# A change to a kernel

A Trainium2 kernel in raw Bass. Each change is traced through the code before it is run; then its result is given, and at the end why.

## The inputs

From the reference program:

~~~python
D_MODEL = 2048
BATCH = 1
SEQ = 256
DEPTH = 1
NH_MLSTM = 4
DQK_MLSTM = 128
DV_MLSTM = 256
MLSTM_CHUNK = 128
GATE_SOFTCAP = 15.0
NH_MOBA = 8
DH_MOBA = 128
MOBA_BLOCK = 256
MOBA_TOPK = 3
MOBA_Q_CHUNK = 64
D_FF = 4 * D_MODEL
EPS = 1e-6
W_MLSTM = NH_MLSTM * DV_MLSTM
W_MOBA = NH_MOBA * DH_MOBA
IN_SIZES = (NH_MLSTM * DQK_MLSTM, NH_MLSTM * DQK_MLSTM, W_MLSTM, W_MLSTM, 2 * NH_MLSTM,
            W_MOBA, W_MOBA, W_MOBA, 2 * D_MODEL)
IN_COLS = int(sum(IN_SIZES))
IN_SPLITS = tuple(int(s) for s in np.cumsum(IN_SIZES)[:-1])
kernel_name = "hybrid_mlstm_moba_gated_block"
_drawn_inputs = setup_inputs
def setup_inputs(seed: int = 0) -> dict:
    key = jax.random.key(seed)
    ks = jax.random.split(key, 16)
    def nrm(k, shape, scale):
        return jax.random.normal(k, shape, jnp.float32) * scale
    gate_offset = jnp.concatenate([jnp.zeros((NH_MLSTM,), jnp.float32), 3.0 * jnp.ones((NH_MLSTM,), jnp.float32)])
    return {
        "x": nrm(ks[0], (BATCH, SEQ, D_MODEL), 1.0),
        "norm_mix": 1.0 + nrm(ks[1], (DEPTH, D_MODEL), 0.02),
        "w_in": nrm(ks[2], (DEPTH, D_MODEL, IN_COLS), D_MODEL ** -0.5),
        "b_if": gate_offset + nrm(ks[3], (DEPTH, 2 * NH_MLSTM), 0.1),
        "norm_h_mlstm": 1.0 + nrm(ks[4], (DEPTH, W_MLSTM), 0.02),
        "norm_q_moba": 1.0 + nrm(ks[5], (DEPTH, DH_MOBA), 0.02),
        "norm_k_moba": 1.0 + nrm(ks[6], (DEPTH, DH_MOBA), 0.02),
        "w_branch_a": nrm(ks[7], (DEPTH, W_MLSTM, D_MODEL), W_MLSTM ** -0.5),
        "w_branch_b": nrm(ks[8], (DEPTH, W_MOBA, D_MODEL), W_MOBA ** -0.5),
        "w_out": nrm(ks[9], (DEPTH, D_MODEL, D_MODEL), D_MODEL ** -0.5),
        "norm_mlp": 1.0 + nrm(ks[10], (DEPTH, D_MODEL), 0.02),
        "w_up": nrm(ks[11], (DEPTH, D_MODEL, D_FF), D_MODEL ** -0.5),
        "w_down": nrm(ks[12], (DEPTH, D_FF, D_MODEL), D_FF ** -0.5),
    }
def setup_inputs(seed=0):
    import zlib
    import numpy as np
    out = dict(_drawn_inputs(seed))
    spreads = {}
    factors = {'norm_mix': 3.754,
     'norm_h_mlstm': 8.0,
     'norm_q_moba': 8.0,
     'norm_k_moba': 8.0,
     'norm_mlp': 3.283}
    for name, (base, spread) in spreads.items():
        noise = np.random.default_rng([zlib.crc32(name.encode()), seed]).standard_normal(out[name].shape)
        drawn = base * np.exp(spread * noise) if base else spread * noise
        out[name] = __import__('jax').numpy.asarray(drawn.astype(out[name].dtype))
    for name, factor in factors.items():
        out[name] = (out[name] * factor).astype(out[name].dtype)
    return out
~~~

## The kernel

This version passes the check below. Parts that the changes do not touch are left out, as marked.

~~~python
from contextlib import ExitStack
import concourse.bass as bass
from concourse import mybir
P = 128
S, D, FF = 256, 2048, 8192
M = S // P
NA, DK, DV = 4, 128, 256
NB, DH = 8, 128
L = 128
CAP = 15.0
EPS = 1e-6
N = 512
KT = D // P
KL = 4
KH = 2
RAW = 4
RING = 4
IF = 2 * NA
# ... lines 19 to 25 stand in the diff
B_OUT = B_BRANCH + 3 * NN
B_UP = B_OUT + NN
FB = 16
# ... lines 29 to 31 left out
F32R = mybir.dt.float32r
I32 = mybir.dt.int32
ALU = mybir.AluOpType
# ... lines 35 to 41 stand in the diff
def p_mlstm(h):
    return 80 + 4 * h
def p_sv(h):
    return 94 + 3 * h
P_HA = 112
VW = DV + 2
OA = NA * VW
def build(nc, x, norm_mix, w_in, b_if, norm_h, norm_q, norm_k, w_a, w_b, w_out, norm_mlp, w_up, w_down, out):
    w_in_t = w_in[0].rearrange("(t p) n -> p t n", p=P)
# ... lines 51 to 56 left out
    out_t = out[0].rearrange("(m p) n -> p m n", p=P)
    with ExitStack() as ctx:
        def sb(name, shape, dt=F32):
# ... lines 60 to 68 stand in the diff
            pass
        merged = sb("merged", [P, 16, 2, S], F32R)
        qTb = attn[:, 0:2048].rearrange("p (h t) -> p h t", h=NB)
# ... lines 72 to 76 left out
        rows = sb("rows", [P, M, OA + NA * DV])
        va = rows[:, :, 0:OA].rearrange("p m (h c) -> p m h c", c=VW)
        oa = rows[:, :, OA:OA + NA * DV]
        qTa = sb("qTa", [P, NA, S])
        kTa = sb("kTa", [P, NA, S])
        gate = sb("gate", [P, 2, M, N])
        gate_f = gate[:, :, :, :].rearrange("p a m n -> p (a m n)")
        sq = gate_f[:, 0:1024]
# ... lines 85 to 90 left out
        probT_f = probT[:, :, :].rearrange("p b c -> p (b c)")
        ident = sb("ident", [P, P])
        dist = sb("dist", [P, 384])
# ... lines 94 to 100 stand in the diff
        g_col = sb("g_col", [P, 42])
# ... lines 102 to 110 stand in the diff
        x_ss = sb("x_ss", [P, M])
        rstd = sb("rstd", [P, M])
        low = sb("low", [P, 2, M])
# ... lines 114 to 120 stand in the diff
        lw_r = gate_f[0:NA, 1024 + 3 * S:1024 + 3 * S + L]
        m1 = sb("m1", [NA, 1])
        ones_r = sb("ones_r", [NA, L])
# ... lines 124 to 133 left out
        ps = ctx.enter_context(nc.psum_tensor("ps", [P, 8, 512], F32))
        def banks(a, b):
            return ps[:, a:b, :].rearrange("p b c -> p (b c)")
        landed = [sem(f"landed{i}") for i in range(RAW)]
# ... lines 138 to 152 stand in the diff
        st_made, arg_made, e_made, wt_made, sv_made, num_kept, den_kept, hr_in, hr_made, ha_made, ha_turned, ha_hi, \
            ha_lo = (sem(s) for s in ("st_made", "arg_made", "e_made", "wt_made", "sv_made", "num_kept", "den_kept",
                                      "hr_in", "hr_made", "ha_made", "ha_turned", "ha_hi", "ha_lo"))
        mg_made, mg_turned, mg_hi, mg_lo = (sem(s) for s in ("mg_made", "mg_turned", "mg_hi", "mg_lo"))
        xr_landed, x2_summed, x2_turned, x2_hi, x2_lo = (
            sem(s) for s in ("xr_landed", "x2_summed", "x2_turned", "x2_hi", "x2_lo"))
        up_kept, up_read, up_squared, up_hi, up_lo_made = (
            sem(s) for s in ("up_kept", "up_read", "up_squared", "up_hi", "up_lo_made"))
        down_m0 = sem("down_m0")
        down_read, stored = sem("down_read"), sem("stored")
        dve_step, pool_step = sem("dve_step"), sem("pool_step")
# ... lines 164 to 167 left out
        def _(sp):
            def load(blk, k, src):
                if not isinstance(blk, int) or blk >= 1:
# ... lines 171 to 177 stand in the diff
                sp.dma_start(rows[:, :, c], x_t[:, :, c]).then_inc(x_landed[k], 16)
                if k == 0:
                    sp.dma_start(raw[:, 0, 0:KH, :], w_in_t[:, 0:KH, first]).then_inc(first_landed, 16)
                if k == 1:
                    sp.dma_start(raw[:, 0, KH:KL, :], w_in_t[:, KH:KL, first]).then_inc(landed[0], 16)
                if k in (3, 5, 7):
# ... lines 184 to 190 stand in the diff
                    for k in range(4):
                        load(blk + g, k, w_in_t[:, KL * k:KL * k + KL, bass.ds(G_COL + D * g + N * n, N)])
                for k in range(4):
                    w = w_b_t if k < 2 else w_a_t
                    load(blk + 2, k, w[:, KL * (k % 2):KL * (k % 2) + KL, bass.ds(N * n, N)])
            branch_loads(0)
            sp.wait_ge(ha_turned, 1)
            sp.dma_start(rows[:, :, 0:D], x_t).then_inc(xr_landed, 16)
            with sp.Fori(1, NN) as n:
                branch_loads(n)
            with sp.Fori(0, NN) as n:
                for k in range(4):
                    load(B_OUT + n, k, w_out_t[:, KL * k:KL * k + KL, bass.ds(N * n, N)])
# ... lines 204 to 211 left out
            for n in range(NN):
                for m in range(M):
                    sp.wait_ge(down_read, M * (NN + n) + m + 1)
                    sp.dma_start(out_t[:, m, N * n:N * n + N], rows[:, m, N * n:N * n + N]).then_inc(stored, 16)
            sp.wait_ge(stored, 16 * NN * M)
        @block.gpsimd
        def _(pool):
            steps = [0]
            def link(ins):
                steps[0] += 1
                ins.then_inc(pool_step, 1)
                pool.wait_ge(pool_step, steps[0])
            link(pool.memset(ident[:, :], 0.0))
            pool.affine_select(out=ident[:, :], in_=ident[:, :], compare_op=ALU.not_equal, fill=1.0, base=0,
                               pattern=[[-1, P]], channel_multiplier=1).then_inc(c_pool, 1)
# ... lines 227 to 244 stand in the diff
            link(pool.tensor_copy(dist[:, :], dist_i[:, :]))
            for c in (0, 256):
                last = pool.affine_select(out=dist[:, c:c + P], in_=dist[:, c:c + P], compare_op=ALU.is_ge, fill=FAR,
                                          base=0, pattern=[[-1, P]], channel_multiplier=1)
            last.then_inc(c_pool, 1)
            def inverse_rms(out_ap, sum_ap, count, done):
                link(pool.tensor_scalar(sum_ap, sum_ap, 1.0 / count, EPS, ALU.mult, ALU.add))
# ... lines 252 to 254 left out
            inverse_rms(rstd[:, :], x_ss[:, :], D, rstd_made)
            pool.wait_ge(x_turned, 8)
            pool.memset(va[:, :, :, DV:VW], 1.0).then_inc(ones_made, 1)
# ... lines 258 to 266 left out
        def _(act):
            act.dma_start(mix_rows[:, :], norm_mix[0].rearrange("(t p) -> t p", p=P)).then_inc(mix_landed, 16)
            def load_constants():
                act.dma_start(g_rows[0:16, :], norm_mlp[0].rearrange("(t p) -> t p", p=P)).then_inc(c_landed, 16)
                act.dma_start(g_rows[16:24, :], norm_h[0].rearrange("(t p) -> t p", p=P)).then_inc(c_landed, 16)
                act.dma_start(g_rows[24:25, :], norm_q).then_inc(c_landed, 16)
# ... lines 273 to 279 stand in the diff
                else:
# ... lines 281 to 292 stand in the diff
                h = 2 * (g - 8)
                for m in range(M):
                    last = act.activation(va[:, m, h:h + 2, 0:DV],
                                          ps[:, 2 * (g % 2) + m, :].rearrange("p (h c) -> p h c", c=DV), ACT.Copy,
                                          scale=rstd[:, m:m + 1])
                last.then_inc(kept[g % 2], 1)
            def squares(b):
                act.wait_ge(w_used, 8 * b + 8)
# ... lines 301 to 308 stand in the diff
                act.wait_ge(low_made, h + 1)
                if h >= 2:
                    act.wait_ge(p_turned, h - 1)
                act.activation(prob[:, h % 2, 0:128], prob[:, h % 2, 0:128], ACT.Exp, scale=-1.0,
                               bias=low[:, h % 2, 0:1], accum_out=psum_p[:, h % 2, 0:1])
                act.activation(prob[:, h % 2, 128:384], prob[:, h % 2, 128:384], ACT.Exp, scale=-1.0,
                               bias=low[:, h % 2, 1:2], accum_out=psum_p[:, h % 2, 1:2]).then_inc(p_made, 1)
            def exps_mlstm(h):
# ... lines 317 to 319 left out
                act.activation(diag, diag, ACT.Exp, scale=-1.0)
                act.activation(e[:, 128:256], ps[:, 4, 128:256], ACT.Exp, scale=-1.0,
                               bias=cols[:, 2, h:h + 1]).then_inc(e_made, 1)
            def jobs(H):
                if H in (9, 11):
                    m = (H - 9) // 2
                    for q in range(8):
                        act.wait_ge(x_landed[q], 16)
                    if m == 1:
# ... lines 329 to 353 stand in the diff
                        continue
                    if b == 0:
# ... lines 356 to 362 left out
                    elif b < 6:
                        keep_rows(b, vb[:, :, N * (b - 4):N * (b - 4) + N])
                    elif b < 10:
                        keep_va(b)
                    else:
                        keep_rows(b, oa[:, :, N * (b - 10):N * (b - 10) + N], ACT.Sigmoid)
                for i in range(4):
                    if H == 8 * i + 17:
                        act.wait_ge(qk_turned, i + 1)
# ... lines 372 to 378 stand in the diff
                        act.wait_ge(qk_turned, 5 + i)
                        dst = qTa if i < 2 else kTa
                        act.activation(dst[:, 2 * (i % 2):2 * (i % 2) + 2, :],
                                       ps[:, 7, :].rearrange("p (h t) -> p h t", h=2), ACT.Copy,
                                       scale=DK ** -0.5 if i < 2 else 1.0).then_inc(qk_kept, 1)
                for h in range(NB):
                    if H == p_moba(h) + 6:
                        exps_moba(h)
                    if H == p_moba(h) + 12:
# ... lines 388 to 390 left out
                        act.activation(probT[:, h % 2, :], ps[:, 5, 0:384], ACT.Copy).then_inc(pt_kept, 1)
                    if H == p_moba(h) + 18:
                        act.wait_ge(hb_made, h + 1)
                        act.activation(branch[:, NB + h, 0, :], ps[:, 6, 0:S], ACT.Copy).then_inc(hb_hi, 1)
# ... lines 395 to 412 left out
            def keep_gate(n, a):
                if not isinstance(n, int):
                    act.wait_ge((mg_turned, mg_made)[a], n)
                act.wait_ge(w_used, 8 * (B_BRANCH + 3 * n + a) + 8)
                for m in range(M):
                    last = act.activation(gate[:, a, m, :], ps[:, 2 * a + m, :], ACT.Sigmoid, scale=rstd[:, m:m + 1])
                last.then_inc(kept[a], 1)
            def merged_hi(n):
                act.wait_ge(mg_turned, n + 1)
                act.activation(merged[:, bass.ds(4 * n, 4), 0, :], banks(4, 6).rearrange("p (t c) -> p t c", t=4),
                               ACT.Copy).then_inc(mg_hi, 1)
            act.wait_ge(c_pool, 1)
            act.activation(warm[:, :], ident[:, 0:1], ACT.Copy)
            act.wait_ge(g_kept, 1)
            for k in range(8):
                if k == 1:
                    load_constants()
                act.wait_ge(x_turned, k + 1)
                for t in range(2 * k, 2 * k + 2):
# ... lines 432 to 439 stand in the diff
                split_hi(H // 8, H % 8)
            for H in range(hn(0) + 8, hn(1) + 8):
                jobs(H)
# ... lines 443 to 458 left out
            for H in range(8 * B_OUT + 8, 8 * B_UP + 12):
                for i in range(NN):
                    if H == 8 * (B_OUT + i) + 13:
                        act.wait_ge(kept[i % 2], 15 + i // 2)
# ... lines 463 to 468 left out
                    if H == 8 * (B_OUT + i) + 14:
                        act.wait_ge(x2_turned, i + 1)
                        b0 = 4 if i < 3 else 0
                        for t in range(4):
                            last = act.activation(xT[:, 4 * i + t, 0, :],
                                                  ps[:, b0 + t // 2, S * (t % 2):S * (t % 2) + S], ACT.Copy,
                                                  scale=g_col[:, G_MLP + 4 * i + t:G_MLP + 4 * i + t + 1])
# ... lines 476 to 478 left out
            for f in range(2):
                blk0 = B_UP + FB * f
                for half in range(2):
                    feat = feats[half]
                    with act.Fori(0, 2) as jj:
                        for u in range(2):
                            j = 4 * half + 2 * jj + u
                            q0 = 4 * ((u + 1) % 2)
                            act.wait_ge(w_used, 8 * (blk0 + j) + 8)
                            act.activation(up_lo, ps[:, q0:q0 + 4, S:2 * S], ACT.Copy).then_inc(up_kept, 1)
                            for i in range(12, 20):
                                if i == 14:
                                    act.wait_ge(up_squared, 8 * f + j + 1)
                                    act.activation(feat[:, bass.ds(4 * (2 * jj + u), 4), 0, :], up_sq,
                                                   ACT.Copy).then_inc(up_hi, 1)
# ... lines 494 to 501 left out
        def _(dve):
            steps = [0]
            def link(ins):
                steps[0] += 1
                ins.then_inc(dve_step, 1)
# ... lines 507 to 514 stand in the diff
                        out=dst[:, t, 1, :], in0=ps[:, b0 + i // 2, S * (i % 2):S * (i % 2) + S],
                        scalar=g_col[:, gain + i:gain + i + 1], in1=dst[:, t, 0, :].bitcast(F32),
                        op0=ALU.mult, op1=ALU.subtract)
                return last
            def turn_blocks(dst, src, first, last, done=None):
                dst = dst.rearrange("p (t m c) -> p m t c", m=M, c=P)
                src = src.rearrange("p m (t c) -> p m t c", c=P)
                for block in range(first, last):
                    r, q = 32 * (block // 4), 32 * (block % 4)
                    turned = dve.transpose(dst[q:q + 32, :, :, r:r + 32], src[r:r + 32, :, :, q:q + 32])
                if done is not None:
                    turned.then_inc(done, 1)
            def if_rows():
                lo, hi = slice(0, L), slice(L, 2 * L)
                link(dve.scalar_tensor_tensor(out=lf[:, :], in0=gi[:, 1, :], scalar=0.0, in1=t_l[:, :],
                                              op0=ALU.min, op1=ALU.subtract))
                for c in (lo, hi):
                    link(dve.tensor_tensor_scan(bcum[:, c], ones_r[:, :], lf[:, c], 0.0, ALU.mult, ALU.add))
                link(dve.tensor_tensor(a_r[:, :], gi[:, 0, :], bcum[:, :], ALU.subtract))
            def if_max_rows():
                lo, hi = slice(0, L), slice(L, 2 * L)
                link(dve.tensor_tensor_scan(g_r[:, lo], a_r[:, lo], a_r[:, lo], 0.0, ALU.max, ALU.max))
                link(dve.tensor_scalar(lw_r[:, :], a_r[:, lo], bcum[:, L - 1:L], None, ALU.add))
                link(dve.tensor_tensor(m1[:, :], bcum[:, L - 1:L], g_r[:, L - 1:L], ALU.add))
                link(dve.tensor_tensor_scan(g_r[:, hi], a_r[:, hi], a_r[:, hi], m1[:, 0:1], ALU.max, ALU.max))
                link(dve.tensor_copy(g_parts[0:NA, :], g_r[:, :]))
                dve.tensor_tensor(g_parts[32:32 + NA, :], g_r[:, :], g_parts[0:NA, :].bitcast(F32), ALU.subtract)
                dve.tensor_tensor(m_r[:, :], bcum[:, :], g_r[:, :], ALU.add).then_inc(if_dve, 1)
            def jobs(H):
                if H == 8:
                    dve.wait_ge(g_turned, 2)
# ... lines 546 to 556 stand in the diff
                        dve.wait_ge(kept[i % 2], i // 2 + 1)
                        dve.wait_ge(rms_made, i + 1)
                        dve.tensor_tensor(n3, n3, rms[:, :].unsqueeze(2).to_broadcast([P, 8, DH]),
                                          ALU.mult).then_inc(nat_scaled, 1)
# ... lines 561 to 572 stand in the diff
                    if H == 62 + 5 * i:
                        b = 6 + i // 2
# ... lines 575 to 610 stand in the diff
                    pr = prob[:, h % 2, :]
                    if H == p_moba(h) + 5:
                        dve.wait_ge(sc_made, h + 1)
                        if h == 0:
                            dve.wait_ge(c_pool, 2)
# ... lines 616 to 618 left out
                        link(dve.scalar_tensor_tensor(out=pr, in0=dist[:, :], scalar=2.0 ** (-8.0 * (h + 1) / NB),
                                                      in1=ps[:, 4, 0:384], op0=ALU.mult, op1=ALU.subtract))
# ... lines 621 to 628 left out
                    if H == p_moba(h) + 18:
                        dve.wait_ge(hb_hi, h + 1)
                        dve.tensor_tensor(branch[:, NB + h, 1, :], ps[:, 6, 0:S], branch[:, NB + h, 0, :].bitcast(F32),
                                          ALU.subtract).then_inc(hb_lo, 1)
                for h in range(NA):
                    e = e_t[:, h % 2, :]
                    if H == p_mlstm(h) + 5:
                        dve.wait_ge(st_made, h + 1)
                        dve.scalar_tensor_tensor(out=e[:, 0:128], in0=ps[:, 4, 0:128], scalar=cols[:, 0, h:h + 1],
                                                 in1=late[:, :], op0=ALU.subtract, op1=ALU.max)
                        dve.scalar_tensor_tensor(out=e[:, 256:384], in0=ps[:, 4, 128:256], scalar=cols[:, 1, h:h + 1],
                                                 in1=late[:, :], op0=ALU.subtract, op1=ALU.max).then_inc(arg_made, 1)
# ... lines 641 to 643 left out
                    if H == p_sv(h) + 5:
                        dve.wait_ge(num_kept, h + 1)
# ... lines 646 to 652 stand in the diff
                    link(dve.tensor_tensor(den[:, :, :], den[:, :, :], floor[:, :, :], ALU.max))
                    link(dve.reciprocal(den_r[:, :, :], den[:, :, :]))
                    link(dve.tensor_tensor(num_ss[:, :, :], num_ss[:, :, :], den_r[:, :, :], ALU.mult))
                    dve.tensor_tensor(num_ss[:, :, :], num_ss[:, :, :], den_r[:, :, :], ALU.mult).then_inc(hr_in, 1)
                if H == p_sv(NA - 1) + 8:
                    dve.wait_ge(hr_made, 1)
                    link(dve.tensor_tensor(h_fac[:, :, :], h_rms[:, :, :], den_r[:, :, :], ALU.mult))
# ... lines 660 to 665 left out
                if H == P_HA + 5:
                    dve.wait_ge(ha_hi, 1)
                    turned_lo(branch, range(8), 4, G_H).then_inc(ha_lo, 1)
            def gated_b(n):
                dve.wait_ge(w_used, 8 * (B_BRANCH + 3 * n) + 20)
                dve.wait_ge(kept[1], 7 + 2 * n)
                for m in range(M):
                    last = dve.tensor_tensor(gate[:, 1, m, :], gate[:, 1, m, :], ps[:, m, :], ALU.mult)
                last.then_inc(kept[0], 1)
            def gated_a(n):
                dve.wait_ge(w_used, 8 * (B_BRANCH + 3 * n) + 24)
                for m in range(M):
                    last = dve.tensor_tensor(gate[:, 0, m, :], gate[:, 0, m, :], ps[:, 2 + m, :], ALU.mult)
                last.then_inc(kept[1], 1)
                dve.wait_ge(kept[0], 8 + 2 * n)
                dve.wait_ge(kept[1], 8 + 2 * n)
# ... lines 682 to 691 left out
            def merged_lo(n):
                dve.wait_ge(mg_hi, n + 1)
# ... lines 694 to 700 stand in the diff
            for k in range(8):
                dve.wait_ge(xh_made, k + 1)
                turned_lo(xT, (2 * k, 2 * k + 1), 4 + k % 4, G_MIX + 2 * k).then_inc(xl_made, 1)
                split_lo(0, k)
            for H in range(8, hn(1) + 8):
                jobs(H)
# ... lines 707 to 724 left out
            for H in range(8 * B_OUT + 8, 8 * B_UP + 12):
                for i in range(NN):
                    if H == 8 * (B_OUT + i) + 11:
                        dve.wait_ge(w_used, 8 * (B_OUT + i) + 8)
# ... lines 729 to 732 left out
                        last.then_inc(kept[i % 2], 1)
                    x2 = rows[:, :, N * i:N * i + N]
                    if H == 8 * (B_OUT + i) + 12:
                        dve.wait_ge(kept[i % 2], 15 + i // 2)
# ... lines 737 to 739 left out
                    if H == 8 * (B_OUT + i) + 14:
                        dve.wait_ge(x2_hi, i + 1)
                        turned_lo(xT, range(4 * i, 4 * i + 4), 4 if i < 3 else 0, G_MLP + 4 * i).then_inc(x2_lo, 1)
# ... lines 743 to 748 left out
            def add_down(f, n):
                for m in range(M):
                    if m == 0:
                        dve.wait_ge(down_m0, NN * f + n + 1)
                    else:
                        dve.wait_ge(w_used, 8 * (B_UP + FB * f + 8 + 2 * n) + 16)
# ... lines 755 to 760 left out
            for f in range(2):
                blk0 = B_UP + FB * f
                for half in range(2):
                    feat = feats[half]
                    with dve.Fori(0, 2) as jj:
                        for u in range(2):
# ... lines 767 to 769 left out
                            dve.tensor_tensor(up_sq, ps[:, q0:q0 + 4, 0:S], up_lo, ALU.add).then_inc(up_read, 1)
# ... lines 771 to 773 left out
                            for i in range(12, 20):
                                if i == 14:
                                    dve.wait_ge(up_hi, 8 * f + j + 1)
                                    ft = feat[:, bass.ds(4 * (2 * jj + u), 4), :, :]
                                    dve.tensor_tensor(ft[:, :, 1, :], up_sq, ft[:, :, 0, :].bitcast(F32),
                                                      ALU.subtract).then_inc(up_lo_made, 1)
# ... lines 780 to 788 left out
        def _(pe):
            def half_rows(blk, k, b0, feat, t0, start=False, stop=False, first_done=None):
                pe.wait_ge(lo_made, 8 * blk + k + 1)
                for m in range(M):
                    for i in range(KH):
                        t, s = t0 + i, k % RING
                        hi = feat[:, t, 0, P * m:P * m + P]
                        lo = feat[:, t, 1, P * m:P * m + P]
                        first, end = start and i == 0, stop and i == KH - 1
                        o = ps[:, b0 + m, :] if isinstance(b0, int) else \
                            ps[:, bass.ds(b0 + m, 1), :].rearrange("p a c -> p (a c)")
                        pe.matmul(o, hi, w_hi[:, s, i, :], start=first, stop=False)
                        pe.matmul(o, hi, w_lo[:, s, i, :], start=False, stop=False)
                        last = pe.matmul(o, lo, w_hi[:, s, i, :], start=False, stop=end)
                    if m == 0 and first_done is not None:
                        last.then_inc(first_done, 1)
                last.then_inc(w_used, 1)
            def half_cols(blk, k, q0):
                pe.wait_ge(lo_made, 8 * blk + k + 1)
                s = k % RING
                def by_hi(j, i):
                    t = KH * k + i
                    return pe.matmul(ps[:, q0 + j, :], w_hi[:, s, i, P * j:P * j + P],
                                     xT[:, t, :, :].rearrange("p a c -> p (a c)"), start=t == 0, stop=t == KT - 1)
                def by_lo(j, i):
                    return pe.matmul(ps[:, q0 + j, 0:S], w_lo[:, s, i, P * j:P * j + P], xT[:, KH * k + i, 0, :],
                                     start=False, stop=False)
                for j in range(4):
                    for part in (by_lo, by_hi) if k == 7 else (by_hi, by_lo):
# ... lines 818 to 823 stand in the diff
            def turn_rows(b0, tiles, src, done):
                for i, t in enumerate(tiles):
                    for m in range(M):
                        last = turn(b0 + i // 2, S * (i % 2) + P * m, src[:, m, P * t:P * t + P])
                last.then_inc(done, 1)
            def turn_x(k):
                pe.wait_ge(x_landed[k], 16)
                if k >= 4:
# ... lines 832 to 860 stand in the diff
                    last.then_inc(if_pe, 1)
                for h in range(NB):
# ... lines 863 to 876 left out
                    if p == p_moba(h) + 13:
                        pe.wait_ge(pt_kept, h + 1)
                        if h == 0:
                            pe.wait_ge(kept[0], 3)
                            pe.wait_ge(kept[1], 3)
# ... lines 882 to 887 left out
                        pe.matmul(ps[:, 6, 128:256], v1, pt[:, 256:384], start=False, stop=True).then_inc(hb_made, 1)
                for h in range(NA):
# ... lines 890 to 896 stand in the diff
                        pe.matmul(ps[:, 7, 0:256], kTa[:, h, 0:128], qTa[:, h, :], start=True, stop=True)
                        pe.matmul(ps[:, 7, 256:384], kTa[:, h, 128:256], qTa[:, h, 128:256], start=True, stop=True)
                        pe.matmul(ps[:, 4, 0:S], pick[:, h, :], g_parts, start=True,
                                  stop=True).then_inc(st_made, 1)
                    if p == p_sv(h):
                        pe.wait_ge(wt_made, h + 1)
                        if h == 0:
                            pe.wait_ge(kept[0], 5)
                            pe.wait_ge(kept[1], 5)
                            pe.wait_ge(ones_made, 1)
# ... lines 907 to 917 left out
            pe.wait_ge(c_pool, 1)
# ... lines 919 to 922 left out
            pe.wait_ge(mix_landed, 16)
            turn(3, 0, mix_rows[:, :]).then_inc(g_turned, 1)
# ... lines 925 to 927 left out
            for b in range(N_WIN):
                if b >= 2:
# ... lines 930 to 939 stand in the diff
                        pe.wait_ge(c_landed, 16 * 6)
                        pe.wait_ge(g_kept, 1)
                        turn(3, 16, g_rows[:, :]).then_inc(g_turned, 1)
                    beside(8 * b + k)
            def branch_block(n, after):
                blk = B_BRANCH + 3 * n
                for a in range(2):
                    pe.wait_ge(kept[a], 6 + 2 * n)
                    for k in range(8):
                        half_rows(blk + a, k, 2 * a, xT, 2 * k, start=k == 0, stop=k == 7)
                        after(8 * a + k)
                for k in range(8):
                    a = k // 4
                    if k % 4 == 0:
                        pe.wait_ge(kept[a], 7 + 2 * n)
# ... lines 955 to 961 left out
            for i in range(NN):
                pe.wait_ge(kept[i % 2], 14 + i // 2)
# ... lines 964 to 967 left out
            for f in range(2):
                blk0 = B_UP + FB * f
                for j in range(2):
                    if f == 1:
                        pe.wait_ge(down_read, M * 2 * (j + 1))
                    elif j == 1:
                        pe.wait_ge(kept[0], 16)
                        pe.wait_ge(kept[1], 16)
# ... lines 976 to 1014 left out
~~~

## The check

Each version is built for the chip and then run in the instruction-level simulator with its race detector on. The run must end, and the outputs must be finite and agree with the reference within bounds. A version can fail by a data race, a semaphore race, a deadlock, NaN or inf, wrong values, a read of memory that it has not written, or a refusal by the build. The simulator fills memory that was never written with NaN and refuses most reads of bytes that still belong to an earlier tile.

## Change 1, to the kernel above

~~~diff
--- before.py
+++ after.py
@@ -19,7 +19,9 @@
 IF_COL = 2 * NA * DK + 2 * NA * DV
 B_COL = IF_COL + IF
 G_COL = B_COL + 3 * NB * DH
-W_IN_COLS = [B_COL + N * i for i in range(6)] + [N * i for i in range(6)]
+W_IN_COLS = [B_COL + N, IF_COL] + [B_COL + N * i for i in range(2, 6)] + [N * i for i in range(6)]
+GATES = 1
+NW = N + IF
 N_WIN = len(W_IN_COLS)
 NN = D // N
 B_BRANCH = N_WIN
@@ -35,7 +37,7 @@
 ACT = mybir.ActivationFunctionType
 AX = mybir.AxisListType.X
 QK_BLOCKS = [0, 1, 2, 3, 6, 7]
-P_IF_SUM, P_IF_ADD, P_IF_ROWS, P_IF_COLS = 9, 14, 25, 48
+P_IF_ROWS, P_IF_COLS = 25, 48
 H_IF = 43
 def p_moba(h):
     return 46 + 4 * h
@@ -60,9 +62,10 @@
             return ctx.enter_context(nc.sbuf_tensor(name, shape, dt))
         def sem(name):
             return ctx.enter_context(nc.semaphore(name))
-        raw = sb("raw", [P, RAW, KL, N])
-        w_hi = sb("w_hi", [P, RING, KH, N], F32R)
-        w_lo = sb("w_lo", [P, RING, KH, N], F32R)
+        raw_wide = sb("raw", [P, RAW, KL, NW])
+        hi_wide = sb("w_hi", [P, RING, KH, NW], F32R)
+        lo_wide = sb("w_lo", [P, RING, KH, NW], F32R)
+        raw, w_hi, w_lo = raw_wide[:, :, :, 0:N], hi_wide[:, :, :, 0:N], lo_wide[:, :, :, 0:N]
         xT = sb("xT", [P, KT, 2, S], F32R)
         branch = sb("branch", [P, 16, 2, S], F32R)
         with nc.sbuf_tensor("attn", [P, 8192], F32) as attn:
@@ -94,7 +97,6 @@
         dist_i = prob[:, 0, :].bitcast(I32)
         late = sb("late", [P, P])
         pick = sb("pick", [P, NA, P], F32R)
-        add2 = sb("add2", [16, IF])
         mix_rows = sb("mix_rows", [16, P])
         g_rows = sb("g_rows", [26, P])
         warm = sb("warm", [P, 1])
@@ -102,9 +104,7 @@
         G_MIX, G_MLP, G_H, G_Q, G_K = 0, 16, 32, 40, 41
         bias_i = sb("bias_i", [NA, 1])
         bias_f = sb("bias_f", [NA, 1])
-        wif = sb("wif", [P, KT, IF])
-        wif2 = sb("wif2", [P, KT * 16 + 112], F32R)
-        g_parts = wif2[:, 0:S]
+        g_parts = merged[:, 15, 0, :]
         half_pow = sb("half_pow", [P, 8])
         ssq = sb("ssq", [P, 8])
         rms = sb("rms", [P, 8])
@@ -114,7 +114,6 @@
         psum_p = sb("psum_p", [P, 2, M])
         psum_r = sb("psum_r", [P, 2, M])
         if_nat = sb("if_nat", [P, M, IF])
-        if_raw = rows[0:16, 0, OA:OA + 512].rearrange("p (a t) -> p a t", a=2)
         gi = rows[0:NA, 0, OA + 512:OA + 1024].rearrange("p (a t) -> p a t", a=2)
         t_e, t_l, lf, bcum = (rows[0:NA, 1, OA + S * i:OA + S * i + S] for i in range(4))
         a_r, g_r, m_r = (gate_f[0:NA, 1024 + S * i:1024 + S * i + S] for i in range(3))
@@ -138,15 +137,15 @@
         slot_clear = sem("slot_clear")
         hi_made, lo_made, w_used = sem("hi_made"), sem("lo_made"), sem("w_used")
         kept = [sem("kept0"), sem("kept1")]
-        mix_landed, c_landed, wif_landed, c_pool, g_turned, g_kept, ones_made = (
-            sem(s) for s in ("mix_landed", "c_landed", "wif_landed", "c_pool", "g_turned", "g_kept", "ones_made"))
+        mix_landed, c_landed, c_pool, g_turned, g_kept, ones_made = (
+            sem(s) for s in ("mix_landed", "c_landed", "c_pool", "g_turned", "g_kept", "ones_made"))
         first_landed = sem("first_landed")
         x_landed = [sem(f"x_landed{i}") for i in range(8)]
         x_turned, xh_made, xl_made, x_summed, rstd_made = (
             sem(s) for s in ("x_turned", "xh_made", "xl_made", "x_summed", "rstd_made"))
         ss_made, rms_made, nat_scaled, qk_turned, qk_kept = (
             sem(s) for s in ("ss_made", "rms_made", "nat_scaled", "qk_turned", "qk_kept"))
-        if_hi, if_lo, if_pe, if_act, if_dve = (sem(s) for s in ("if_hi", "if_lo", "if_pe", "if_act", "if_dve"))
+        if_pe, if_act, if_dve = (sem(s) for s in ("if_pe", "if_act", "if_dve"))
         sc_made, low_made, p_made, p_scaled, p_turned, pt_kept, hb_made, hb_hi, hb_lo = (
             sem(s) for s in ("sc_made", "low_made", "p_made", "p_scaled", "p_turned", "pt_kept",
                              "hb_made", "hb_hi", "hb_lo"))
@@ -171,7 +170,8 @@
                     sp.wait_ge(lo_made, 8 * blk - 8 + 2 * k + 2)
                     if not isinstance(blk, int):
                         sp.sem_inc(slot_clear, 1)
-                sp.dma_start(raw[:, k, :, :], src).then_inc(landed[k], 16)
+                dst = raw_wide[:, k, :, :] if isinstance(blk, int) and blk == GATES else raw[:, k, :, :]
+                sp.dma_start(dst, src).then_inc(landed[k], 16)
             first = slice(W_IN_COLS[0], W_IN_COLS[0] + N)
             for k in range(8):
                 c = slice(2 * P * k, 2 * P * k + 2 * P)
@@ -184,7 +184,7 @@
                     load(0, k // 2, w_in_t[:, KL * (k // 2):KL * (k // 2) + KL, first])
             for b in range(1, N_WIN):
                 for k in range(4):
-                    load(b, k, w_in_t[:, KL * k:KL * k + KL, W_IN_COLS[b]:W_IN_COLS[b] + N])
+                    load(b, k, w_in_t[:, KL * k:KL * k + KL, W_IN_COLS[b]:W_IN_COLS[b] + (NW if b == GATES else N)])
             def branch_loads(n):
                 blk = B_BRANCH + 3 * n
                 for g in range(2):
@@ -227,18 +227,13 @@
             pool.memset(half_pow[:, :], -0.5)
             pool.memset(ones_r[:, :], 1.0)
             pool.memset(late[:, :], 0.0)
-            pool.memset(pick[:, :, :].bitcast(F32), 0.0)
-            link(pool.memset(add2[:, :], 0.0))
+            link(pool.memset(pick[:, :, :].bitcast(F32), 0.0))
             pool.affine_select(out=late[:, :], in_=late[:, :], compare_op=ALU.is_ge, fill=MASKED, base=0,
                                pattern=[[1, P]], channel_multiplier=-1)
             link(pool.affine_select(out=pick[:, :, :], in_=pick[:, :, :], compare_op=ALU.not_equal, fill=1.0, base=0,
                                     pattern=[[-1, NA], [0, P]], channel_multiplier=1))
             pool.affine_select(out=pick[:, :, :], in_=pick[:, :, :], compare_op=ALU.not_equal, fill=1.0, base=-32,
                                pattern=[[-1, NA], [0, P]], channel_multiplier=1)
-            link(pool.affine_select(out=add2[:, :], in_=add2[:, :], compare_op=ALU.not_equal, fill=1.0, base=0,
-                                    pattern=[[-1, IF]], channel_multiplier=1))
-            link(pool.affine_select(out=add2[:, :], in_=add2[:, :], compare_op=ALU.not_equal, fill=1.0, base=-IF,
-                                    pattern=[[-1, IF]], channel_multiplier=1))
             pool.iota(dist_i[:, 0:128], pattern=[[-1, P]], base=0, channel_multiplier=1)
             pool.iota(dist_i[:, 128:256], pattern=[[-1, P]], base=P, channel_multiplier=1)
             link(pool.iota(dist_i[:, 256:384], pattern=[[-1, P]], base=0, channel_multiplier=1))
@@ -273,7 +268,6 @@
                 act.dma_start(g_rows[25:26, :], norm_k).then_inc(c_landed, 16)
                 act.dma_start(bias_i[:, :], b_if[0, 0:NA].rearrange("(h a) -> h a", a=1)).then_inc(c_landed, 16)
                 act.dma_start(bias_f[:, :], b_if[0, NA:IF].rearrange("(h a) -> h a", a=1)).then_inc(c_landed, 16)
-                act.dma_start(wif[:, :, :], w_in_t[:, :, IF_COL:IF_COL + IF]).then_inc(wif_landed, 16)
             def split_hi(blk, k):
                 if isinstance(blk, int) and 8 * blk + k == 0:
                     act.wait_ge(first_landed, 16)
@@ -281,12 +275,18 @@
                     act.wait_ge(landed[k // 2], 16 * blk + 16)
                 if not isinstance(blk, int) or 8 * blk + k >= RING:
                     act.wait_ge(w_used, 8 * blk + k - RING + 1)
-                act.activation(w_hi[:, k % RING, :, :], raw[:, k // 2, KH * (k % 2):KH * (k % 2) + KH, :],
+                wide = isinstance(blk, int) and blk == GATES
+                src, dst = (raw_wide, hi_wide) if wide else (raw, w_hi)
+                act.activation(dst[:, k % RING, :, :], src[:, k // 2, KH * (k % 2):KH * (k % 2) + KH, :],
                                ACT.Copy).then_inc(hi_made, 1)
             def keep_rows(g, dst, func=ACT.Copy):
                 act.wait_ge(w_used, 8 * g + 8)
                 for m in range(M):
-                    last = act.activation(dst[:, m, :], ps[:, 2 * (g % 2) + m, :], func, scale=rstd[:, m:m + 1])
+                    if g == GATES:
+                        last = act.activation(dst[:, m, :].rearrange("p (a c) -> p a c", a=2),
+                                              ps[:, 2 + 4 * m:4 + 4 * m, IF:IF + S], func, scale=rstd[:, m:m + 1])
+                    else:
+                        last = act.activation(dst[:, m, :], ps[:, 2 * (g % 2) + m, :], func, scale=rstd[:, m:m + 1])
                 last.then_inc(kept[g % 2], 1)
             def keep_va(g):
                 act.wait_ge(w_used, 8 * g + 8)
@@ -301,8 +301,10 @@
                 if b >= 1:
                     act.wait_ge(rms_made, b)
                 for g in range(M * 4):
-                    c = P * (g % 4)
-                    last = act.activation(sq[:, P * g:P * g + P], ps[:, 2 * (b % 2) + g // 4, c:c + P], ACT.Square,
+                    bank, c = 2 * (b % 2) + g // 4, P * (g % 4)
+                    if b == GATES:
+                        bank, c = 2 + 4 * (g // 4) + g % 4 // 2, IF + P * (g % 2)
+                    last = act.activation(sq[:, P * g:P * g + P], ps[:, bank, c:c + P], ACT.Square,
                                           scale=rstd[:, g // 4:g // 4 + 1], accum_out=ssq[:, g:g + 1])
                 last.then_inc(ss_made, 1)
             def exps_moba(h):
@@ -329,25 +331,16 @@
                         act.wait_ge(x_summed, 1)
                     act.activation(gate_f[:, :], rows[:, m, 0:D], ACT.Square,
                                    accum_out=x_ss[:, m:m + 1]).then_inc(x_summed, 1)
-                if H == 7:
-                    act.wait_ge(wif_landed, 16)
-                    act.wait_ge(if_dve, 1)
-                    act.activation(wif2[:, 0:KT * 16].rearrange("p (t c) -> p t c", c=16)[:, :, 0:IF], wif[:, :, :],
-                                   ACT.Copy).then_inc(if_hi, 1)
-                if H == P_IF_SUM + 5:
-                    act.wait_ge(if_pe, 1)
-                    act.activation(if_raw[:, :, :], ps[0:16, 7, :].rearrange("p (a t) -> p a t", a=2),
-                                   ACT.Copy).then_inc(if_act, 1)
                 if H == H_IF:
-                    act.wait_ge(if_dve, 3)
+                    act.wait_ge(if_dve, 2)
                     act.activation(gi[:, :, :], gi[:, :, :], ACT.Tanh).then_inc(if_act, 1)
                 if H == H_IF + 2:
-                    act.wait_ge(if_dve, 4)
+                    act.wait_ge(if_dve, 3)
                     act.activation(t_e[:, :], t_e[:, :], ACT.Exp, scale=-1.0).then_inc(if_act, 1)
-                    act.wait_ge(if_act, 3)
+                    act.wait_ge(if_act, 2)
                     act.activation(t_l[:, :], t_e[:, :], ACT.Ln, bias=1.0).then_inc(if_act, 1)
                 if H == P_IF_COLS + 6:
-                    act.wait_ge(if_dve, 6)
+                    act.wait_ge(if_dve, 5)
                     act.activation(floor[:, :, :], cols[:, 3:5, :], ACT.Exp, scale=-1.0).then_inc(if_act, 1)
                 for b in range(N_WIN):
                     if H != 8 * b + 12:
@@ -372,7 +365,8 @@
                         act.wait_ge(g_kept, 2)
                         src = banks(4 + 2 * (i % 2), 6 + 2 * (i % 2)).rearrange("p (h t) -> p h t", h=4)
                         dst, g = (qTb, G_Q) if i < 2 else (kTb, G_K)
-                        act.activation(dst[:, 4 * (i % 2):4 * (i % 2) + 4, :], src, ACT.Copy,
+                        h = 4 * ((i + 1) % 2) if i < 2 else 4 * (i % 2)
+                        act.activation(dst[:, h:h + 4, :], src, ACT.Copy,
                                        scale=g_col[:, g:g + 1]).then_inc(qk_kept, 1)
                 for i in range(4):
                     if H == 65 + 5 * i:
@@ -432,8 +426,6 @@
                     last = act.activation(xT[:, t, 0, :], ps[:, 4 + k % 4, S * (t % 2):S * (t % 2) + S], ACT.Copy,
                                           scale=g_col[:, G_MIX + t:G_MIX + t + 1])
                 last.then_inc(xh_made, 1)
-                if k == 7:
-                    jobs(7)
                 split_hi(0, k)
             for H in range(8, hn(0) + 8):
                 jobs(H)
@@ -507,8 +499,10 @@
                 dve.wait_ge(dve_step, steps[0])
             def split_lo(blk, k):
                 dve.wait_ge(hi_made, 8 * blk + k + 1)
-                dve.tensor_tensor(w_lo[:, k % RING, :, :], raw[:, k // 2, KH * (k % 2):KH * (k % 2) + KH, :],
-                                  w_hi[:, k % RING, :, :].bitcast(F32), ALU.subtract).then_inc(lo_made, 1)
+                wide = isinstance(blk, int) and blk == GATES
+                src, hi, lo = (raw_wide, hi_wide, lo_wide) if wide else (raw, w_hi, w_lo)
+                dve.tensor_tensor(lo[:, k % RING, :, :], src[:, k // 2, KH * (k % 2):KH * (k % 2) + KH, :],
+                                  hi[:, k % RING, :, :].bitcast(F32), ALU.subtract).then_inc(lo_made, 1)
             def turned_lo(dst, tiles, b0, gain):
                 for i, t in enumerate(tiles):
                     last = dve.scalar_tensor_tensor(
@@ -546,11 +540,6 @@
                     link(dve.tensor_copy(g_col[:, 16:42], ps[:, 3, 16:42]))
                     dve.tensor_scalar(g_col[:, G_Q:G_Q + 1], g_col[:, G_Q:G_Q + 1], DH ** -0.5, None,
                                       ALU.mult).then_inc(g_kept, 1)
-                if H == 8:
-                    dve.wait_ge(if_hi, 1)
-                    w = wif2[:, 0:KT * 16].rearrange("p (t c) -> p t c", c=16)
-                    dve.tensor_tensor(w[:, :, IF:16], wif[:, :, :], w[:, :, 0:IF].bitcast(F32),
-                                      ALU.subtract).then_inc(if_lo, 1)
                 for i in range(4):
                     n3 = nat[i % 2].rearrange("p m (h c) -> p (m h) c", c=DH)
                     if H == 8 * i + 14:
@@ -561,12 +550,12 @@
                     if H == 8 * i + 15:
                         dve.wait_ge(nat_scaled, i + 1)
                         if i == 1:
-                            dve.wait_ge(if_dve, 2)
+                            dve.wait_ge(if_dve, 1)
                         if i == 2:
                             dve.wait_ge(qk_kept, 1)
                         if i == 3:
                             dve.wait_ge(qk_kept, 2)
-                            dve.wait_ge(if_dve, 3)
+                            dve.wait_ge(if_dve, 2)
                         turn_blocks(banks(4 + 2 * (i % 2), 6 + 2 * (i % 2)), nat[i % 2], 0, 8)
                     if H == 8 * i + 16:
                         turn_blocks(banks(4 + 2 * (i % 2), 6 + 2 * (i % 2)), nat[i % 2], 8, 16, qk_turned)
@@ -575,36 +564,36 @@
                         dve.wait_ge(kept[b % 2], b // 2 + 1)
                         dve.wait_ge(qk_kept, 4 + i)
                         if i == 0:
-                            dve.wait_ge(if_dve, 6)
+                            dve.wait_ge(if_dve, 5)
                         turn_blocks(ps[:, 7, :], nat[b % 2][:, :, S * (i % 2):S * (i % 2) + S], 0, 8)
                     if H == 63 + 5 * i:
                         b = 6 + i // 2
                         turn_blocks(ps[:, 7, :], nat[b % 2][:, :, S * (i % 2):S * (i % 2) + S], 8, 16, qk_turned)
-                if H == P_IF_ADD + 5:
-                    dve.wait_ge(if_pe, 2)
+                if H == 8 * GATES + 13:
+                    dve.wait_ge(kept[GATES], 1)
                     dve.memset(g_parts.bitcast(F32), 0.0)
                     for m in range(M):
-                        last = dve.tensor_scalar(if_nat[:, m, :], ps[:, 7, IF * m:IF * m + IF], rstd[:, m:m + 1], None,
+                        last = dve.tensor_scalar(if_nat[:, m, :], ps[:, 2 + 4 * m, 0:IF], rstd[:, m:m + 1], None,
                                                  ALU.mult)
                     last.then_inc(if_dve, 1)
                 if H == P_IF_ROWS + 8:
-                    dve.wait_ge(if_pe, 3)
+                    dve.wait_ge(if_pe, 1)
                     for a, bias in enumerate((bias_i, bias_f)):
                         last = dve.tensor_scalar(gi[:, a, :], ps[0:NA, 7, S * a:S * a + S], bias[:, 0:1], 1.0 / CAP,
                                                  ALU.add, ALU.mult)
                     last.then_inc(if_dve, 1)
                 if H == H_IF + 1:
-                    dve.wait_ge(if_act, 2)
+                    dve.wait_ge(if_act, 1)
                     link(dve.tensor_scalar(gi[:, :, :], gi[:, :, :], CAP, None, ALU.mult))
                     dve.scalar_tensor_tensor(out=t_e[:, :], in0=gi[:, 1, :], scalar=-1.0, in1=gi[:, 1, :],
                                              op0=ALU.mult, op1=ALU.max).then_inc(if_dve, 1)
                 if H == H_IF + 3:
-                    dve.wait_ge(if_act, 4)
+                    dve.wait_ge(if_act, 3)
                     if_rows()
                 if H == H_IF + 4:
                     if_max_rows()
                 if H == P_IF_COLS + 5:
-                    dve.wait_ge(if_pe, 4)
+                    dve.wait_ge(if_pe, 2)
                     dve.tensor_copy(cols[:, :, :], ps[:, 7, 0:5 * NA].rearrange("p (a h) -> p a h", h=NA))\
                        .then_inc(if_dve, 1)
                 for h in range(NB):
@@ -646,7 +635,7 @@
                         dve.tensor_copy(den[:, :, h], ps[:, 5:7, DV:DV + 1].rearrange("p m c -> p (m c)"))\
                            .then_inc(den_kept, 1)
                 if H == p_sv(NA - 1) + 6:
-                    dve.wait_ge(if_act, 5)
+                    dve.wait_ge(if_act, 4)
                     dve.wait_ge(den_kept, NA)
                     link(dve.scalar_tensor_tensor(out=den[:, :, :], in0=den[:, :, :], scalar=-1.0, in1=den[:, :, :],
                                                   op0=ALU.mult, op1=ALU.max))
@@ -694,7 +683,6 @@
                 mg = merged[:, bass.ds(4 * n, 4), :, :]
                 dve.tensor_tensor(mg[:, :, 1, :], banks(4, 6).rearrange("p (t c) -> p t c", t=4),
                                   mg[:, :, 0, :].bitcast(F32), ALU.subtract).then_inc(mg_lo, 1)
-            dve.memset(wif2[:, :].bitcast(F32), 0.0).then_inc(if_dve, 1)
             dve.wait_ge(g_turned, 1)
             dve.tensor_copy(g_col[:, 0:16], ps[:, 3, 0:16]).then_inc(g_kept, 1)
             dve.wait_ge(g_kept, 1)
@@ -818,6 +806,21 @@
                         for i in range(KH):
                             last = part(j, i)
                 last.then_inc(w_used, 1)
+            def gate_rows(k):
+                pe.wait_ge(lo_made, 8 * GATES + k + 1)
+                cols_of = (slice(0, IF + S), slice(IF + S, NW))
+                for m in range(M):
+                    for i in range(KH):
+                        t, s = 2 * k + i, k % RING
+                        hi, lo = (xT[:, t, a, P * m:P * m + P] for a in range(2))
+                        out_of = (ps[:, 2 + 4 * m, 0:IF + S], ps[:, 3 + 4 * m, IF:IF + S])
+                        for o, c in zip(out_of, cols_of):
+                            pe.matmul(o, hi, hi_wide[:, s, i, c], start=t == 0, stop=False)
+                        for o, c in zip(out_of, cols_of):
+                            pe.matmul(o, hi, lo_wide[:, s, i, c], start=False, stop=False)
+                        for o, c in zip(out_of, cols_of):
+                            last = pe.matmul(o, lo, hi_wide[:, s, i, c], start=False, stop=t == KT - 1)
+                last.then_inc(w_used, 1)
             def turn(dst_bank, col, src):
                 r, c = src.shape
                 return pe.transpose(ps[0:c, dst_bank, col:col + r], src, ident[0:r, 0:r])
@@ -832,29 +835,15 @@
                     pe.wait_ge(xl_made, k - 3)
                 turn_rows(4 + k % 4, (2 * k, 2 * k + 1), rows, x_turned)
             def beside(p):
-                if p == P_IF_SUM:
-                    pe.wait_ge(if_lo, 1)
-                    for t in range(KT):
-                        last = pe.matmul(ps[:, 7, :], wif2[:, 16 * t:16 * t + P],
-                                         xT[:, t, :, :].rearrange("p a c -> p (a c)"), start=t == 0, stop=t == KT - 1)
-                    last.then_inc(if_pe, 1)
-                if p == P_IF_ADD:
-                    pe.wait_ge(if_act, 1)
-                    pe.wait_ge(c_pool, 2)
-                    for m in range(M):
-                        for a in range(2):
-                            last = pe.matmul(ps[:, 7, IF * m:IF * m + IF], if_raw[:, a, P * m:P * m + P], add2[:, :],
-                                             start=a == 0, stop=a == 1)
-                    last.then_inc(if_pe, 1)
                 if p == P_IF_ROWS:
-                    pe.wait_ge(if_dve, 2)
+                    pe.wait_ge(if_dve, 1)
                     pe.wait_ge(qk_kept, 2)
                     for a in range(2):
                         for m in range(M):
                             last = turn(7, S * a + P * m, if_nat[:, m, NA * a:NA * a + NA])
                     last.then_inc(if_pe, 1)
                 if p == P_IF_COLS:
-                    pe.wait_ge(if_dve, 5)
+                    pe.wait_ge(if_dve, 4)
                     pe.wait_ge(qk_kept, 4)
                     for i, r in enumerate((a_r[:, 0:L], a_r[:, L:S], lw_r[:, :], m_r[:, 0:L], m_r[:, L:S])):
                         last = turn(7, NA * i, r)
@@ -890,7 +879,8 @@
                     if p == p_mlstm(h):
                         if h == 0:
                             pe.wait_ge(qk_kept, 8)
-                            pe.wait_ge(if_dve, 6)
+                            pe.wait_ge(c_pool, 2)
+                            pe.wait_ge(if_dve, 5)
                             pe.wait_ge(low_made, NB)
                         else:
                             pe.wait_ge(wt_made, h)
@@ -930,10 +920,15 @@
                     pe.wait_ge(kept[b % 2], b // 2)
                 elif b == 1:
                     pe.wait_ge(g_kept, 2)
+                if b == GATES + 2:
+                    pe.wait_ge(if_dve, 1)
                 for k in range(8):
                     if b == 0:
                         pe.wait_ge(xl_made, k + 1)
-                    half_rows(b, k, 2 * (b % 2), xT, 2 * k, start=k == 0, stop=k == 7)
+                    if b == GATES:
+                        gate_rows(k)
+                    else:
+                        half_rows(b, k, 2 * (b % 2), xT, 2 * k, start=k == 0, stop=k == 7)
                     if b == 0 and k < 6:
                         turn_x(k + 2)
                     if b == 0 and k == 4:
~~~

### Trace

1. Hunks in order.
- `W_IN_COLS` swaps the two q blocks and starts block 1 at `IF_COL`; `GATES = 1`, `NW = 520`. `P_IF_SUM` and `P_IF_ADD` go.
- `raw`, `w_hi`, `w_lo` become 512-column views of 520-column tensors.
- `add2`, `wif`, `wif2`, `if_raw`, `wif_landed`, `if_hi`, `if_lo` go; `g_parts` becomes `merged[:, 15, 0, :]`.
- SP loads a wide block 1.
- Pool: the link moves to the `pick` memset.
- ACT: wide `split_hi`, `keep_rows` and `squares` for block 1, renumbered waits, `dst` half swapped.
- DVE: wide `split_lo`, renumbered waits, gate read at H = 21, memset moved there.
- PE: `gate_rows`, both `beside` matmul jobs removed, new waits at b == 3 and at `p_mlstm(0)`.

2. Columns. `IF_COL` = 2·512 + 2·1024 = 3072 and `B_COL` = 3080. Block 1 covers 3072..3591: 8 gate columns, then q columns 0..511 (heads 0-3). Block 0 starts at `B_COL + 512` (heads 4-7). Blocks 2..5 start at `B_COL` + 1024, 1536, 2048, 2560, and blocks 6..11 at 0..2560 as before. `h = 4 * ((i + 1) % 2)` gives 4 for i = 0 and 0 for i = 1, which matches. For i = 2, 3 it gives 0, 4. Closed.

3. Loads. For blk 1 both sides are [128, 4, 520]. `sp.wait_ge(lo_made, 8 * blk - 8 + 2 * k + 2)` is 2, 4, 6, 8 for k = 0..3, so each raw slot has been split by DVE before reuse. ACT read it earlier, since `lo_made` follows `hi_made`. The columns 512..519 of a slot are read only by the wide split of block 1, after `landed[k // 2]` reaches 32. Narrow blocks never read them. Closed.

4. Ring. Wide `split_hi` waits `w_used` at 8 + k − 3. `gate_rows` increments `w_used` once per k, as `half_rows` does, and waits `lo_made` 9..16. The counts stay aligned.

5. `gate_rows` outputs. m = 0 writes bank 2 columns 0..263 and bank 3 columns 8..263; m = 1 writes banks 6 and 7 likewise. Input slices are 0:264 and 264:520, widths 264 and 256, equal to the outputs and each inside one bank. For t = 0 the first hi·hi matmul has start set, once per bank. The Trainium skill (PSUM) says such a start clears the bits of the whole 2 KiB bank. Does another open group share it? Each of the four banks holds one group, so no partial sum is lost. The stop flag falls on t = 15 only.

6. Are banks 6 and 7 free at p = 8? `turn_x(6)` and `turn_x(7)` wrote them. In block 0, k = 7 waits `xl_made` ≥ 8, and DVE reads each after `xh_made`, so ACT and DVE reads are over. Bank 3 held the constant turn; b == 1 waits `g_kept` 2. Closed. The old bank 7 jobs at p = 9 and 14 are gone, with their ACT and DVE partners.

7. Readers of block 1. `squares(1)`: g = 0..3 give (bank, c) = (2,8), (2,136), (3,8), (3,136); g = 4..7 give banks 6, 7. These are q columns 0, 128, 256, 384. `keep_rows` reads `ps[:, 2 + 4 * m:4 + 4 * m, 8:264]`, [128, 2, 256], into a 512-wide row split as (2, 256). Right order. The calling lines are left out, but PE's reuse guard on `kept` already requires the squares to precede the keep on ACT's strict FIFO.

8. DVE at H = 21 waits `kept[1]` ≥ 1, then reads `ps[:, 2, 0:8]` and `ps[:, 6, 0:8]`. ACT is finished with these banks. PE in block 2 writes banks 0, 1. Could PE's block 3 overwrite bank 2? `if b == GATES + 2: pe.wait_ge(if_dve, 1)` closes it. Could the transposes of i = 1 into banks 6, 7 at H = 23 overtake? `dve.wait_ge(if_dve, 1)` closes that, and `nat_scaled` follows `kept[1]`. At H = 15, i = 0 touches banks 4, 5 only, beside PE on 2, 3, 6, 7. No collision.

9. Cycle? DVE at H = 21 needs ACT at H = 20, which needs `w_used` 16, which needs `lo_made` 16 (H = 15). PE's block 3 needs `lo_made` 25, later than H = 21. The chain runs forward.

10. Renumbering. `if_dve`: if_nat 1, gi 2, t_e 3, m_r 4, cols 5. Waits: PE rows 1, ACT tanh 2, exp 3, PE cols 4, floor 5, DVE i = 3 on 2, bank 7 transposes on 5, `p_mlstm` 5. `if_act`: tanh 1, exp 2, ln 3, floor 4; waits 1, 2, 3, 4. `if_pe`: rows 1, cols 2; waits 1, 2. All match. `c_landed` still gets six increments for `16 * 6`.

11. Lost orderings. PE's `c_pool` 2 wait was in the removed job; it now stands at `p_mlstm(0)`, before `pick` is read. DVE reads `ones_r` at H = 46, before its own `c_pool` 2 wait at H = 51. Is it ordered? Pool sets `ones_r` before `inverse_rms`, and DVE waited `rms_made` at H = 14, a later Pool instruction, complete on every core. Closed. In the Pool prologue the `pick` memset is now linked before both selects, and the first select is still linked before the second.

12. `g_parts`. `merged` takes the bytes of the released `attn`: 8192 floats each. Tile 15, part 0 is floats 7680..7935. `qTb` holds 0..2047. The lines placing `kTb`, `vb` and `nat` are left out, so whether another live view crosses 7680..7935 between H = 21 and p = 92 cannot be decided. `merged` itself writes tile 15 at n = 3 at the earliest, after every mLSTM read. The memset covers all 128 partitions before DVE writes rows 0..3 and 32..35, and `if_dve` 5 orders PE's read behind both, so no unwritten row is contracted. The view keeps F32R, as the old one did. A view holding mLSTM numerators would be written only after PE's later matmuls, hence harmless; a `nat` view there would corrupt values.

13. Space. Growth is 512 + 256 + 256 = 1024 bytes per partition. Removed: `wif` 512, `wif2` 368·4 = 1472, `add2` 32, together 2016. The total shrinks.

14. Weighing. Columns, banks, counts and ordering all close. The riskiest new access is the gate read of banks 2 and 6, closed by `pe.wait_ge(if_dve, 1)` at b == 3 and by the same wait on DVE at i = 1. The one open point is the alias of `g_parts` in `attn`, on which no printed line shows a clash. The forecast is a pass.

Verdict before the run: it passes the check (chance of passing: 76 in 100).

### Result

The version failed with a data race.

~~~text
RaceCondition: Single-core race (core 0)
READ(attn) without proper synchronization with prior op WRITE(merged) which is DVE instruction #58, but this READ is only synchronized with DVE instructions through #54.
Prior Instruction I-2570 : DVE Memset wait:S[kept1]>=1 out=[dt.float32@merged_set+7680:[[8192, 128], [1, 256]]] mode=Const constant=0 
Current Instruction I-2577 : DVE TensorTensor wait:S[rms_made]>=2 out=[dt.float32@attn_set+7168:[[8192, 128], [1, 1024]]] in=[dt.float32@attn_set+7168:[[8192, 128], [1, 1024]], dt.float32@rms_set:[[8, 128], [1, 8], [0, 128]]] op=AluOpType.mult  update:S[nat_scaled]++1
~~~

## Trying a fix

Step 12 left open whether a `nat` view crosses floats 7680..7935. The message settles it: the Memset I-2570 writes `merged_set+7680`, and I-2577 then scales 1024 floats of `attn_set` from 7168. `g_parts` needs bytes of its own from H = 21 through p = 92.

~~~diff
--- before.py
+++ after.py
@@ -98,5 +98,6 @@
         late = sb("late", [P, P])
         pick = sb("pick", [P, NA, P], F32R)
-        mix_rows = sb("mix_rows", [16, P])
+        g_parts = sb("g_parts", [P, S], F32R)[:, :]
+        mix_rows = g_parts[0:16, 0:P].bitcast(F32)
         g_rows = sb("g_rows", [26, P])
         warm = sb("warm", [P, 1])
@@ -105,5 +106,4 @@
         bias_i = sb("bias_i", [NA, 1])
         bias_f = sb("bias_f", [NA, 1])
-        g_parts = merged[:, 15, 0, :]
         half_pow = sb("half_pow", [P, 8])
         ssq = sb("ssq", [P, 8])
~~~

The memset and the gate rows no longer touch `attn`. The new tensor costs 1024 bytes and `mix_rows` gives back 512, so with step 13's saving of 992 the total stays 480 below the kernel before the change. `mix_rows` is read before `g_turned` 1, which DVE awaits long before H = 21. Remaining risks are the float32 view as a DMA target and a hidden fault in the new gate path; a pass is likelier. Chance of passing: 80 in 100.

The patched version was refused by the build.

~~~text
DOES NOT COMPILE: [INTERNAL_ERROR] [NCC_INLA001] Unhandled exception with message: === BIR verification failed ===
Reason: Instruction output is consumed by FP32r matmult I-5645 but is not rounded to FP32r
Instruction: I-685
Opcode: DMACopy
Instruction Source: (DMACopy: I-685)Source Kernel "kernel:"File "kernel.py",line 263
Output index: 0
Argument AP:
Access Pattern: [[256,16],[1,128]]
Offset: 0
Memory Location: {g_parts}@SB<0,224960>(128x1024)#Internal DebugInfo: <g_parts||[128, 256]>
[cut]
~~~

### A second try, on top of the first

The run does not refute the first cause; the build stopped earlier, because the patch fell short. I-685 is the DMACopy of `norm_mix` into `mix_rows`, 16 rows of 128 floats at offset 0 of `g_parts`. This DMA does not round to FP32r, and the message says that the FP32r matmul I-5645, likely the `pick` one, consumes that location. The rest is cut. `g_parts` must keep only its zero memset and its own F32R writes, so `mix_rows` has to leave it. A separate `mix_rows` tensor would cost 32 bytes more than the kernel before the change. `gate_f` is F32 and first printed as written at H = 9, by ACT after `g_kept` 1, which follows `g_turned` 1 and so PE's only read of `mix_rows`. Its first 128 floats can hold `mix_rows` at no cost.

~~~diff
--- before.py
+++ after.py
@@ -99,5 +99,5 @@
         pick = sb("pick", [P, NA, P], F32R)
         g_parts = sb("g_parts", [P, S], F32R)[:, :]
-        mix_rows = g_parts[0:16, 0:P].bitcast(F32)
+        mix_rows = gate_f[0:16, 0:P]
         g_rows = sb("g_rows", [26, P])
         warm = sb("warm", [P, 1])
~~~

The only writers of `g_parts` left are the zero memset, a form that `pick` already uses, and the two F32R row writes, so the rounding check should hold. The space total is that of the first patch. The DMA, the transpose and ACT's square at H = 9 are chained by `mix_landed`, `g_turned` and `g_kept`. A left-out early use of `gate_f`, or a fault in the gate path that the build has not let run, remains possible. Chance of passing: 83 in 100.

The patched version passed the check.

The pass confirms that `g_parts` outside `attn` and `mix_rows` outside an FP32r operand satisfy the check; the patched version was not run on a chip. The patch cures both faults and keeps the change, but gives up 512 of the 992 bytes saved. Left-out lines could use `gate_f` earlier, and "PE's only read of `mix_rows`" is only the one printed. A separate `mix_rows` tensor is another place to mend, untried.

## Why change 1 failed

The rule, from the message, is that a DVE read needs a wait or an explicit drain covering an earlier DVE write of the same bytes. Here even such a wait would only order the zeros before the read of live q. Before the change `wif2`, a tensor of its own, kept the memset off `nat[1]`.

The second rule comes from the build: it refuses an instruction whose output it takes to be consumed by an FP32r matmul and not rounded to FP32r. The first patch broke it by laying a DMA destination over bytes of `g_parts`. The zero memset through a float32 view is accepted, as the pass shows. The memset would have replaced the DMA's data before the matmul read it, but the build refused the DMA all the same.

A chip would be harmed by the first fault. Two `tensor_scalar` operations intervene, and the Trainium skill (VectorE) reports that one intervening operation removes the stale read, but the zeros land in live q on every schedule (not run).

The trace in hindsight. Step 12 computed the right range, then wrote "cannot be decided", and step 14 said "no printed line shows a clash". Step 14 also said that "ordering all close", which is false: the memset at H = 21 and the scaling of `nat[1]` at H = 22 touch the same bytes with no wait between them that covers the memset. The trace never added up the live views. `qTb` fills 0..2047. `kTb` is indexed with 8 heads of 256 (2048 floats), `vb` with 2 × 1024 (2048), and two `nat` buffers with 2 × 512 each (2048). The sum is 8192, the size of `attn`. The lines that place most of them are left out, but if they lie side by side in `attn` they fill it, and 7680..7935 lies in one of them. Each is in use somewhere between H = 21 and p = 92, so every such placement fails. The step even wrote that a `nat` view "would corrupt values", and did not follow it.

It also missed the return damage: block 7's rows enter `nat[1]` before the transposes of H = 72, which would overwrite the `g_parts` made at H = 47 before PE reads them from p = 80 (not run).

The recounts in steps 2, 5, 10 and 13 hold. The saving of step 13 exceeds the net 512 bytes that the patched version spends on a separate `g_parts`.

To carry over. When a change moves a scratch buffer into a tensor that aliases released bytes, add up the sizes of the views living there and compare the new buffer's lifetime, from first memset to last read, with each of them. Check also that every writer of the new buffer's tensor suits every reader: the build refused a float32 DMA destination that was a view of an FP32r matmul's operand, although a later memset replaces its bytes.
